# A change to a kernel

A Trainium2 kernel in Tile. Each change is traced through the code before it is run; then its result is given, and at the end why.

## The inputs

From the reference program:

~~~python
D_MODEL = 1024
BATCH = 1
SEQ = 512
DEPTH = 1
CONV_DIM = 512
CONV_WIDTH = 31
GLA_HEADS = 4
GLA_DK = 128
GLA_DV = 256
GLA_LOWRANK = 16
GLA_TAU = 16.0
GLA_CHUNK = 64
QK_DIM = GLA_HEADS * GLA_DK
V_DIM = GLA_HEADS * GLA_DV
N_BRANCH = 2
N_GROUPS = 4
EXPERTS_PER_GROUP = 8
N_EXPERTS = N_GROUPS * EXPERTS_PER_GROUP
TOP_K = 2
D_EXPERT = 512
EPS = 1e-6
N_MOD = 6
IN_SIZES = (2 * CONV_DIM, QK_DIM, QK_DIM, V_DIM, V_DIM, GLA_LOWRANK, N_BRANCH * D_MODEL)
IN_DIM = 2 * CONV_DIM + 2 * QK_DIM + 2 * V_DIM + GLA_LOWRANK + N_BRANCH * D_MODEL
kernel_name = "hybrid_conv_gla_hmoe_adaln_block"
_drawn_inputs = setup_inputs
def setup_inputs(seed: int = 0) -> dict:
    key = jax.random.key(seed)
    ks = jax.random.split(key, 32)
    f32 = jnp.float32
    L, D = DEPTH, D_MODEL
    def nrm(k, shape, scale):
        return jax.random.normal(k, shape, f32) * scale
    def gain(k, shape):
        return 1.0 + 0.05 * jax.random.normal(k, shape, f32)
    return {
        "x": jax.random.normal(ks[0], (BATCH, SEQ, D), f32),
        "c": jax.random.normal(ks[1], (BATCH, D), f32),
        "w_ada": nrm(ks[2], (L, D, N_MOD * D), 0.5 * D ** -0.5),
        "b_ada": nrm(ks[3], (L, N_MOD * D), 0.02),
        "g_norm1": gain(ks[4], (L, D)),
        "w_in": nrm(ks[5], (L, D, IN_DIM), D ** -0.5),
        "w_dw": nrm(ks[6], (L, CONV_WIDTH, 1, CONV_DIM), CONV_WIDTH ** -0.5),
        "b_dw": nrm(ks[7], (L, CONV_DIM), 0.02),
        "g_conv_ln": gain(ks[8], (L, CONV_DIM)),
        "b_conv_ln": nrm(ks[9], (L, CONV_DIM), 0.02),
        "w_conv_pw": nrm(ks[10], (L, CONV_DIM, D), CONV_DIM ** -0.5),
        "b_conv_pw": nrm(ks[11], (L, D), 0.02),
        "w_a2": nrm(ks[12], (L, GLA_LOWRANK, QK_DIM), GLA_LOWRANK ** -0.5),
        "b_a2": nrm(ks[13], (L, QK_DIM), 0.02),
        "g_gla_norm": gain(ks[14], (L, V_DIM)),
        "w_gla_o": nrm(ks[15], (L, V_DIM, D), V_DIM ** -0.5),
        "w_out": nrm(ks[16], (L, D, D), D ** -0.5),
        "g_norm2": gain(ks[17], (L, D)),
        "w_router_g": nrm(ks[18], (L, D, N_GROUPS), D ** -0.5),
        "b_router_g": nrm(ks[19], (L, N_GROUPS), 0.01),
        "w_router_e": nrm(ks[20], (L, D, N_EXPERTS), D ** -0.5),
        "b_router_e": nrm(ks[21], (L, N_EXPERTS), 0.01),
        "w1": nrm(ks[22], (L, N_EXPERTS, D, D_EXPERT), D ** -0.5),
        "w3": nrm(ks[23], (L, N_EXPERTS, D, D_EXPERT), D ** -0.5),
        "w2": nrm(ks[24], (L, N_EXPERTS, D_EXPERT, D), D_EXPERT ** -0.5),
        "w_ada_f": nrm(ks[25], (D, 2 * D), 0.5 * D ** -0.5),
        "b_ada_f": nrm(ks[26], (2 * D,), 0.02),
        "g_final": gain(ks[27], (D,)),
    }
def setup_inputs(seed=0):
    import zlib
    import numpy as np
    out = dict(_drawn_inputs(seed))
    spreads = {}
    factors = {'b_ada': 3.148,
     'g_norm1': 4.174,
     'b_dw': 8.0,
     'g_conv_ln': 6.823,
     'b_conv_ln': 23.778,
     'b_conv_pw': 23.677,
     'b_a2': 8.0,
     'g_gla_norm': 7.477,
     'g_norm2': 3.353,
     'b_router_g': 8.0,
     'b_router_e': 31.064}
    for name, (base, spread) in spreads.items():
        noise = np.random.default_rng([zlib.crc32(name.encode()), seed]).standard_normal(out[name].shape)
        drawn = base * np.exp(spread * noise) if base else spread * noise
        out[name] = __import__('jax').numpy.asarray(drawn.astype(out[name].dtype))
    for name, factor in factors.items():
        out[name] = (out[name] * factor).astype(out[name].dtype)
    return out
~~~

## The kernel

This version passes the check below. Parts that the changes do not touch are left out, as marked.

~~~python
from contextlib import ExitStack
import concourse.bass as bass
import concourse.tile as tile
from concourse import mybir
from concourse._compat import with_exitstack
from concourse.masks import make_identity
F32 = mybir.dt.float32
F32R = mybir.dt.float32r
BF16 = mybir.dt.bfloat16
I32 = mybir.dt.int32
U32 = mybir.dt.uint32
AF = mybir.ActivationFunctionType
ALU = mybir.AluOpType
PSUM = bass.MemoryType.PSUM
P = 128
S = 512
D = 1024
ND = D // P
NT = S // P
# ... lines 20 to 22 left out
H = 4
# ... lines 24 to 27 left out
NG = 4
EPG = 8
NE = NG * EPG
NR = NG + NE
NP = NE // 2
# ... lines 33 to 43 left out
CW = 256
LO_EVERY, LO_V = 2, 1
@with_exitstack
def kernel_body(ctx: ExitStack, tc: tile.TileContext, a, dbg=None):
    nc = tc.nc
    V, A, G, T, SY = nc.vector, nc.scalar, nc.gpsimd, nc.tensor, nc.sync
    def tt(out, in0, in1, op):
        V.tensor_tensor(out, in0, in1, op=op)
    def stt(out, in0, scalar, in1, op0, op1):
        V.scalar_tensor_tensor(out, in0, scalar, in1, op0=op0, op1=op1)
    def split(src, hi, lo):
        A.copy(hi, src)
        tt(lo, src, hi.bitcast(F32), ALU.subtract)
    cp = ctx.enter_context(tc.tile_pool(name="cp", bufs=1))
    ps = ctx.enter_context(tc.tile_pool(name="ps", bufs=1, space=PSUM))
    ctx.enter_context(tc.manual_schedule(engines={mybir.EngineType.SP}))
# ... lines 60 to 65 left out
    def tl(tag, name, shape=None, dt=F32):
        n, w = LOW.get(tag) or HIGH[tag]
        return (plo if tag in LOW else pa).tile([P, w] if shape is None else list(shape), dt, tag=tag, bufs=n, name=name)
    def bank(tag, name):
        n = {"mm": 4, "tr": 2, "g": 2}[tag]
        return ps.tile([P, 512], F32, tag=tag, bufs=n, name=name)
# ... lines 72 to 107 left out
    ident = cp.tile([P, P], F32, name="ident")
# ... lines 109 to 130 left out
    V.tensor_scalar(iota128, ii, 1.0, None, op0=ALU.add)
# ... lines 132 to 150 left out
    pt = bank("tr", "pt_c1")
    T.transpose(pt[:, 0:32], rows1, ident[0:32, 0:32])
    V.tensor_copy(cols1, pt[:, 0:32])
    cact = cp.tile([P, ND], F32, name="cact")
# ... lines 155 to 157 left out
    for t in range(NT):
        junk = tl("sr", f"junk{t}")
        A.activation(junk, xin[t], AF.Square, accum_out=ssx[:, t:t + 1])
    A.activation(rx, ssx, AF.Sqrt, bias=epsc, scale=1.0 / D)
# ... lines 162 to 164 left out
    uhi = cp.tile([P, ND, S], F32R, tag="U", bufs=2, name="uhi")
    ulo = cp.tile([P, ND, S], F32R, tag="U", bufs=2, name="ulo")
# ... lines 167 to 175 left out
    def passes(mm, o, ahi, alo, bhi, blo, first, last):
        mm(o, ahi, bhi, start=first, stop=False)
        mm(o, ahi, blo, start=False, stop=False)
        mm(o, alo, bhi, start=False, stop=last)
    for j in range(ND):
# ... lines 181 to 183 left out
        for k in range(ND):
# ... lines 185 to 187 left out
            else:
                stt(ac, w, cact[:, k:k + 1], ac, ALU.mult, ALU.add)
        px = bank("tr", f"px{j}")
        for t in range(NT):
            T.transpose(px[:, t * P:(t + 1) * P], xin[t][:, j * P:(j + 1) * P], ident)
        pc = bank("tr", f"pc{j}")
        for g in range(2):
            T.matmul(pc[:, g:g + 1], ac[:, g * P:(g + 1) * P], ones[:, 0:1], start=True, stop=True)
        ab = pa.tile([P, 2], F32, tag="ab", bufs=2, name=f"ab{j}")
        tt(ab, pc[:, 0:2], cols1[:, 8 + j:8 + j + 9:8], ALU.add)
        amul = pa.tile([P, 1], F32, tag="amul", bufs=2, name=f"amul{j}")
        stt(amul, ab[:, 1:2], 1.0, cols1[:, 24 + j:25 + j], ALU.add, ALU.mult)
        uf = tl("qk", f"uf{j}")
        A.activation(uhi[:, j, :], px, AF.Identity, bias=ab[:, 0:1], scale=amul)
        A.activation(uf, px, AF.Identity, bias=ab[:, 0:1], scale=amul)
        G.tensor_tensor(ulo[:, j, :], uf, uhi[:, j, :].bitcast(F32), op=ALU.subtract)
        whi = tl("hi", f"whi0_{j}", (P, 2, CW), F32R)
        wlo = tl("lo", f"wlo0_{j}", (P, 2, CW), F32R)
        A.copy(whi, wst[j])
        G.tensor_tensor(wlo, wst[j], whi.bitcast(F32), op=ALU.subtract)
        prods = [(acc0[i], whi[:, i // 2, i % 2 * P:(i % 2 + 1) * P], wlo[:, i // 2, i % 2 * P:(i % 2 + 1) * P]) for i in range(4)]
        prods.append((pa1, wa1h[:, j, :], wa1l[:, j, :]))
        for o, wh, wl in prods:
            T.matmul(o, wh, uhi[:, j, :], start=(j == 0), stop=False)
            T.matmul(o, wl, uhi[:, j, :], start=False, stop=False)
        for o, wh, wl in prods:
            T.matmul(o, wh, ulo[:, j, :], start=False, stop=(j == ND - 1))
    background, rate = [], [0]
    turn = [0]
    def low_part(lo, raw, hi):
        turn[0] += 1
        (V if turn[0] % LO_EVERY < LO_V else G).tensor_tensor(lo, raw, hi.bitcast(F32), op=ALU.subtract)
# ... lines 220 to 222 left out
    def after(ins, other):
        tc.add_manual_dep(raw_ins(ins), raw_ins(other).name, NOSYNC, reason="order")
    class stream:
        def __init__(self):
            self.first = True
        def mm(self, *args, **kw):
            ins = T.matmul(*args, **kw)
            if self.first and chain[0] is not None:
# ... lines 231 to 235 left out
    def piece(src, name):
        shape = list(src.shape)
        raw = tl("raw", "raw" + name, shape)
        SY.dma_start(raw, src)
        hi = tl("hi", "hi" + name, shape, F32R)
        lo = tl("lo", "lo" + name, shape, F32R)
        with tc.high_priority():
            A.copy(hi, raw)
            low_part(lo, raw, hi)
        for _ in range(rate[0]):
            if background:
                background.pop(0)()
        return hi, lo
    def feature_tile(w, f, uh, ul, evac, name):
        n = w.shape[1]
        so = stream()
        hi, lo = piece(w[:, :, f * P:(f + 1) * P], f"{name}{f}")
        o = bank("mm", f"fm{name}{f}")
        for k in range(n):
            passes(so.mm, o, hi[:, k, :], lo[:, k, :], uh(k), ul(k), k == 0, k == n - 1)
        so.end()
        evac(o)
    def feature_major(off, evac):
        for i in range(CW // P):
            feature_tile(w_in[:, :, off:off + CW], i, lambda k: uhi[:, k, :], lambda k: ulo[:, k, :],
                         lambda o, i=i: evac(i, o), f"w{off}_")
    def token_major(off, evac):
        so = stream()
        os = [bank("mm", f"tm{off}_{q}") for q in range(2)]
        for kh in range(2):
            hi, lo = piece(w_in[:, 4 * kh:4 * kh + 4, off:off + CW], f"w{off}_{kh}")
            for t in range(NT):
                oh = os[t // 2][:, (t % 2) * CW:(t % 2 + 1) * CW]
                us = slice(t * P, (t + 1) * P)
                for kk in range(4):
                    k = 4 * kh + kk
                    passes(so.mm, oh, uhi[:, k, us], ulo[:, k, us], hi[:, kk, :], lo[:, kk, :],
                           k == 0 and t % 2 == 0, k == ND - 1 and t % 2 == 1)
        so.end()
        for q in range(2):
            evac(q, os[q].rearrange("p (t f) -> p t f", t=2))
    cols2 = pa.tile([P, WID * NC], F32, name="cols2")
    pt = bank("tr", "pt_c2")
    T.transpose(pt[:, 0:WID * NC], rows2, ident[0:WID * NC, 0:WID * NC])
    V.tensor_scalar(cols2, pt[:, 0:WID * NC], 0.5, None, op0=ALU.mult)
    cols3 = plo.tile([P, 28], F32, name="cols3")
    pt = bank("tr", "pt_c3")
    T.transpose(pt[:, 0:28], rows3, ident[0:28, 0:28])
    V.tensor_copy(cols3, pt[:, 0:28])
    gq = plo.tile([P, ND], F32, name="gq")
    V.tensor_scalar(gq, cols3[:, 20:28], 0.25, None, op0=ALU.mult)
    bpwh = plo.tile([P, ND], F32, name="bpwh")
# ... lines 288 to 290 left out
    def conv_taps(ct):
        wc = lambda w: cols2[:, w * NC + ct:w * NC + ct + 1]
        V.tensor_scalar(y[ct], z[ct], wc(WID - 1), cols3[:, ct:ct + 1], op0=ALU.mult, op1=ALU.add)
        for w in range(WID - 2, -1, -1):
            s = WID - 1 - w
            stt(y[ct][:, s:], z[ct][:, 0:S - s], wc(w), y[ct][:, s:], ALU.mult, ALU.add)
    def gate(ct, pz, pg):
        sg = tl("tmp", f"sg{ct}")
        A.activation(sg, pg, AF.Tanh, scale=0.5)
        stt(z[ct], sg, 1.0, pz, ALU.add, ALU.mult)
    gate(0, acc0[0], acc0[2])
    gate(1, acc0[1], acc0[3])
    held = {}
# ... lines 304 to 309 left out
    split(a1, a1h, a1l)
    wa2h, wa2l = tl("yc", "wa2h", dt=F32R), tl("yc", "wa2l", dt=F32R)
    split(wa2, wa2h, wa2l)
    ez = [tl("sr", f"ez{i}", (P, 2, S)) for i in range(2)]
    mz = [tl("sr", f"mz{i}", (P, 2, S)) for i in range(2)]
    for t in range(NT):
        pz = bank("g", f"pz{t}")
        us = slice(t * P, (t + 1) * P)
        passes(T.matmul, pz, a1h[:, us], a1l[:, us], wa2h, wa2l, True, True)
# ... lines 319 to 322 left out
    for i in range(2):
        ln = A.activation(ez[i], ez[i], AF.Ln, bias=1.0)
        after(ln, exp)
        tt(mz[i], mz[i], ez[i], ALU.subtract)
    for t in range(NT):
        lgp = bank("g", f"lgp{t}")
        for h in range(H):
            T.matmul(lgp[:, h * P:(h + 1) * P], mz[t // 2][:, t % 2, h * P:(h + 1) * P], tri, start=True, stop=True)
# ... lines 331 to 334 left out
    def ev_q(base):
        def ev(i, o):
            for t in range(NT):
                A.activation(qb[t][:, base + i, :], o[:, t * P:(t + 1) * P], AF.Copy, scale=QSCALE)
        return ev
    def ev_k(base):
        def ev(i, o):
            for t in range(NT):
                A.copy(kb[t][:, base + i, :], o[:, t * P:(t + 1) * P])
# ... lines 344 to 350 left out
    def scores(t):
        b = held["b", t]
        at = tl("attn", f"attn{t}", (P, H, P))
        attn[t] = at
        pd = bank("g", f"pd{t}")
        for h in range(H):
            T.matmul(pd[:, h * P:(h + 1) * P], kb[t][:, h, :], qb[t][:, h, :], start=True, stop=True)
        tt(at, pd.rearrange("p (h i) -> p h i", h=H), ident.unsqueeze(1).to_broadcast([P, H, P]), ALU.mult)
        bf = b.rearrange("p h i -> p (h i)")
        kf = kb[t].rearrange("p h i -> p (h i)")
        qf = qb[t].rearrange("p h i -> p (h i)")
        for l in range(7):
            s = 1 << l
            m = H * P // (2 * s)
            half = lambda x: x.rearrange("p (m g s) -> p m g s", g=2, s=s)
            dd = tl("dd", f"dd{t}_{l}")
            ref = half(bf)[:, :, 0, s - 1:s].to_broadcast([P, m, s])
            tt(half(dd)[:, :, 0, :], ref, half(bf)[:, :, 0, :], ALU.subtract)
            tt(half(dd)[:, :, 1, :], half(bf)[:, :, 1, :], ref, ALU.subtract)
            A.activation(dd, dd, AF.Exp)
            mm = tl("mm", f"m{t}_{l}", (P, H, P))
            mf = mm.rearrange("p h i -> p (h i)")
            tt(half(mf)[:, :, 0, :], half(dd)[:, :, 0, :], half(kf)[:, :, 0, :], ALU.mult)
            tt(half(mf)[:, :, 1, :], half(dd)[:, :, 1, :], half(qf)[:, :, 1, :], ALU.mult)
            pl = bank("g", f"pl{t}_{l}")
# ... lines 376 to 388 stand in the diff
        def ev_v(q, o, c=c):
            for g in range(2):
                A.copy(vt[2 * q + g][:, c * CW:(c + 1) * CW], o[:, g, :])
        token_major(OFF_V + c * CW, ev_v)
    scores(0)
    scores(1)
    for c in range(4):
        def ev_r(q, o, c=c):
            th = tl("tmp", f"th{c}_{q}", (P, 2, CW))
            A.activation(th, o, AF.Tanh, scale=0.5)
            for g in range(2):
                stt(sr[2 * q + g][:, c * CW:(c + 1) * CW], th[:, g, :], 1.0, o[:, g, :], ALU.add, ALU.mult)
        token_major(OFF_R + c * CW, ev_r)
    st = pa.tile([P, H, DV], F32, name="st")
    def block(t):
        b = held["b", t]
        at = attn[t]
        po = [bank("tr", f"po{t}_{i}") for i in range(2)]
        if t > 0:
            eb = tl("eb", f"eb{t}", (P, H, P))
            A.activation(eb, b, AF.Exp)
            tt(eb, eb, qb[t], ALU.mult)
        for h in range(H):
            oh = po[h // 2][:, (h % 2) * DV:(h % 2 + 1) * DV]
            T.matmul(oh, at[:, h, :], vt[t][:, h * DV:(h + 1) * DV], start=True, stop=(t == 0))
            if t > 0:
                T.matmul(oh, eb[:, h, :], st[:, h, :], start=False, stop=True)
        if t + 1 < NT:
            kd = tl("kd", f"kd{t}", (P, H, P))
            tt(kd, b[:, :, P - 1:P].to_broadcast([P, H, P]), b, ALU.subtract)
            A.activation(kd, kd, AF.Exp)
            tt(kd, kd, kb[t], ALU.mult)
            pk = bank("g", f"pk{t}")
            for h in range(H):
                T.transpose(pk[:, h * P:(h + 1) * P], kd[:, h, :], ident)
            kt = tl("kt", f"kt{t}", (P, H, P))
            A.copy(kt.rearrange("p h i -> p (h i)"), pk)
            el = pa.tile([P, H], F32, tag="el", bufs=1, name=f"el{t}")
            A.activation(el, b[:, :, P - 1], AF.Exp)
            for i in range(2):
                pst = bank("g", f"pst{t}_{i}")
                for g in range(2):
                    h = 2 * i + g
                    T.matmul(pst[:, g * DV:(g + 1) * DV], kt[:, h, :], vt[t][:, h * DV:(h + 1) * DV], start=True, stop=True)
                    if t == 0:
                        V.tensor_copy(st[:, h, :], pst[:, g * DV:(g + 1) * DV])
                    else:
                        stt(st[:, h, :], st[:, h, :], el[:, h:h + 1], pst[:, g * DV:(g + 1) * DV], ALU.mult, ALU.add)
        so = pa.tile([P, H], F32, tag="so", bufs=2, name=f"so{t}")
        for h in range(H):
            jk = tl("tmp", f"jk{t}_{h}", (P, DV))
            A.activation(jk, po[h // 2][:, (h % 2) * DV:(h % 2 + 1) * DV], AF.Square, accum_out=so[:, h:h + 1])
        A.activation(so, so, AF.Sqrt, bias=epsc, scale=1.0 / DV)
        V.reciprocal(so, so)
        for h in range(H):
            fs = slice(h * DV, (h + 1) * DV)
            stt(sr[t][:, fs], po[h // 2][:, (h % 2) * DV:(h % 2 + 1) * DV], so[:, h:h + 1], sr[t][:, fs], ALU.mult, ALU.mult)
    for t in range(NT):
        block(t)
        if t + 2 < NT:
            scores(t + 2)
    oh = []
    for k in range(ND):
        if k < 4:
            x = tl("v", f"ohl{k}", (P, 2, S), F32R)
            oh.append((x[:, 0, :], x[:, 1, :]))
        else:
            oh.append((tl("qk", f"ohi{k}", dt=F32R), tl("qk", f"olo{k}", dt=F32R)))
        pt = bank("tr", f"pot{k}")
        for t in range(NT):
            T.transpose(pt[:, t * P:(t + 1) * P], sr[t][:, k * P:(k + 1) * P], ident)
# ... lines 460 to 501 stand in the diff
                cs = slice(i * 512, (i + 1) * 512)
                o = bank("tr", f"pr_{name}{i}")
                with tc.high_priority():
                    T.matmul(o, ones, acc[:, cs], start=True, stop=True)
                if gain is None:
# ... lines 507 to 520 stand in the diff
    s1 = tl("tmp", "csum")
    G.tensor_tensor(s1, y[0], y[1], op=ALU.add)
    G.tensor_tensor(s1, s1, y[2], op=ALU.add)
    G.tensor_tensor(s1, s1, y[3], op=ALU.add)
    pmean = bank("tr", "pmean")
    T.matmul(pmean, onesc, s1, start=True, stop=True)
    for ct in range(NC):
        tt(y[ct], y[ct], pmean, ALU.subtract)
    s2 = tl("tmp", "csq")
    A.activation(s2, y[0], AF.Square)
    for ct in range(1, NC):
        q = tl("tmp", f"sq{ct}")
        A.activation(q, y[ct], AF.Square)
        G.tensor_tensor(s2, s2, q, op=ALU.add)
    pvar = bank("tr", "pvar")
    T.matmul(pvar, onesc, s2, start=True, stop=True)
    rstd = tl("tmp", "rstd")
    A.activation(rstd, pvar, AF.Sqrt, bias=epsc)
    V.reciprocal(rstd, rstd)
    yhi, ylo = [], []
    for ct in range(NC):
        tt(y[ct], y[ct], rstd, ALU.mult)
        A.activation(y[ct], y[ct], AF.Silu, bias=cols3[:, 8 + ct:9 + ct], scale=cols3[:, 4 + ct:5 + ct])
        yhi.append(tl("zy", f"yhi{ct}", dt=F32R))
        ylo.append(tl("zy", f"ylo{ct}", dt=F32R))
        split(y[ct], yhi[ct], ylo[ct])
    yc = []
    for c in range(4):
        def ev_g0(i, o, c=c):
# ... lines 550 to 556 stand in the diff
        for i in range(2):
            f = 2 * c + i
            so = stream()
            o = bank("mm", f"pw{f}")
            ws = slice(i * P, (i + 1) * P)
            for k in range(NC):
                passes(so.mm, o, hi[:, k, ws], lo[:, k, ws], yhi[k], ylo[k], k == 0, k == NC - 1)
            so.end()
            q = tl("tmp", f"ypw{f}")
            A.activation(q, o, AF.Identity, bias=bpwh[:, f:f + 1], scale=0.5)
            stt(yc[f], yc[f], 1.0, q, ALU.add, ALU.mult)
    th1 = []
    for c in range(4):
        def ev_g1(i, o, c=c):
            th1.append(tl("zy", f"th1_{2 * c + i}"))
            A.activation(th1[-1], o, AF.Tanh, scale=0.5)
        feature_major(OFF_G + D + c * CW, ev_g1)
    w_go = a["w_gla_o"][0].rearrange("(k p) f -> p k f", p=P)
    mhi = cp.tile([P, ND, S], F32R, tag="U", bufs=2, name="mhi")
    mlo = cp.tile([P, ND, S], F32R, tag="U", bufs=2, name="mlo")
    def ev_m(f):
        def ev(o):
            stt(th1[f], th1[f], 1.0, o, ALU.add, ALU.mult)
            tt(yc[f], yc[f], th1[f], ALU.add)
            split(yc[f], mhi[:, f, :], mlo[:, f, :])
        return ev
    for f in range(ND):
        feature_tile(w_go, f, lambda k: oh[k][0], lambda k: oh[k][1], ev_m(f), "go")
    rate[0] = len(background)
    while background:
# ... lines 587 to 621 stand in the diff
        pl = bank("g", f"plg{name}")
# ... lines 623 to 646 stand in the diff
        tt(sq, ss2[:, t, 0:1], ss2[:, t, 1:2], ALU.add)
        A.activation(r2[:, t:t + 1], sq, AF.Sqrt, bias=epsc, scale=1.0 / D)
        V.reciprocal(r2[:, t:t + 1], r2[:, t:t + 1])
        lg = sm("lg", NG + NR)
        V.memset(lg[:, 0:NG], -BIG)
        stt(lg[:, NG:NG + NR], logits(f"t{t}"), r2[:, t:t + 1], const, ALU.mult, ALU.add)
        lm = sm("lm", NE)
        V.memset(lm, -BIG)
        gm = sm("gm", 8)
        V.max(out=gm, in_=lg[:, 0:2 * NG])
        gi = sm("gi", 8, U32)
        V.max_index(out=gi, in_max=gm, in_values=lg[:, 0:2 * NG])
        gf = sm("gf", 1)
        V.tensor_copy(gf, gi[:, 0:1])
        mk = sm("mk", NE, U32)
        V.tensor_scalar(mk, grp, gf, None, op0=ALU.is_equal)
        V.copy_predicated(lm, mk, lg[:, 2 * NG:2 * NG + NE])
        em = sm("em", 8)
        V.max(out=em, in_=lm)
        ei = sm("ei", 8, U32)
        V.max_index(out=ei, in_max=em, in_values=lm)
        ef = sm("ef", 2)
        V.tensor_scalar(ef, ei[:, 0:2], 1.0, None, op0=ALU.add)
        oh0 = sm("oh0", NE)
        V.tensor_scalar(oh0, iota128[:, 0:NE], ef[:, 0:1], None, op0=ALU.is_equal)
        oh1 = sm("oh1", NE)
        V.tensor_scalar(oh1, iota128[:, 0:NE], ef[:, 1:2], None, op0=ALU.is_equal)
        tt(ohs[:, t, :], oh0, oh1, ALU.add)
        pp = bank("g", f"pp{t}")
        for q in range(t):
            T.matmul(pp[:, 0:NE], onesb, ohs[:, q, :], start=(q == 0), stop=False)
        T.matmul(pp[:, 0:NE], strict, ohs[:, t, :], start=(t == 0), stop=True)
        ok = sm("ok", NE)
        stt(ok, pp[:, 0:NE], float(CAP), ohs[:, t, :], ALU.is_lt, ALU.mult)
        d = sm("d", NE)
        tt(d, pp[:, 0:NE], halves, ALU.add)
        tt(d, d, ok, ALU.mult)
        tt(sp[:, t, :], d[:, 0:NP], d[:, NP:NE], ALU.max)
        V.tensor_copy(posf[:, t, :], pp[:, 0:NE])
        ng = sm("ng", 1)
        V.tensor_scalar(ng, gm[:, 0:1], -1.0, None, op0=ALU.mult)
        eg = sm("eg", NG)
        sg = sm("sg", 1)
        A.activation(eg, lg[:, NG:2 * NG], AF.Exp, bias=ng, accum_out=sg)
        dv = sm("dv", 1)
        tt(dv, em[:, 1:2], em[:, 0:1], ALU.subtract)
        ed = sm("ed", 1)
        A.activation(ed, dv, AF.Exp)
        den = sm("den", 1)
        stt(den, ed, 1.0, sg, ALU.add, ALU.mult)
        w0 = sm("w0", 1)
        V.reciprocal(w0, den)
        w1 = sm("w1", 1)
        tt(w1, w0, ed, ALU.mult)
# ... lines 701 to 731 stand in the diff
        V.tensor_scalar(d, posf, base, None, op0=ALU.subtract)
        ok = px.tile([P, NT, NE], F32, tag="s_ok", name="s_ok" + name)
        V.tensor_scalar(ok, d, 0.0, None, op0=ALU.is_ge)
        tt(ok, ok, ohs, ALU.mult)
        lt = px.tile([P, NT, NE], F32, tag="s_lt", name="s_lt" + name)
        V.tensor_scalar(lt, d, float(CAP), None, op0=ALU.is_lt)
        tt(ok, ok, lt, ALU.mult)
# ... lines 739 to 792 stand in the diff
            pw = bank("g", f"pw{name}{q}")
            for t in range(NT):
                T.matmul(pw[:, 0:1], sel2[:, t, q * P:(q + 1) * P].bitcast(F32), cols(q)[1][:, t], start=(t == 0), stop=(t == NT - 1))
            w = wk("wsl", f"wsl{name}{q}", [P, 1])
            V.tensor_copy(w, pw[:, 0:1])
            ws.append(w)
            pt = bank("tr", f"pbk{name}{q}")
            for t in range(NT):
                T.transpose(pt[:, t * P:(t + 1) * P], sel2[:, t, q * P:(q + 1) * P].bitcast(F32), ident)
            b = wk("back", f"back{name}{q}", [P, S], F32R)
# ... lines 803 to 817 stand in the diff
                    A.activation(s1, o, AF.Silu)
                else:
                    tt(s1, s1, o, ALU.mult)
            pt = bank("tr", f"pht{name}{q}")
            for f in range(4):
# ... lines 823 to 839 stand in the diff
                for c in range(2):
                    for t in range(NT):
                        o = bank("mm", f"pc{name}{t}{c}{q}")
                        cs = slice(c * 512, (c + 1) * 512)
                        for z in qs:
                            for i in range(2):
# ... lines 846 to 854 stand in the diff
        slots("m")
        with tc.For_i(0, NP) as p:
            spc = px.tile([P, NT, 1], F32, tag="spc", name="spc")
# ... lines 858 to 869 stand in the diff
        tt(r3[:, t:t + 1], ss3[:, t, 0:1], ss3[:, t, 1:2], ALU.add)
        A.activation(r3[:, t:t + 1], r3[:, t:t + 1], AF.Sqrt, bias=epsc, scale=1.0 / D)
        V.reciprocal(r3[:, t:t + 1], r3[:, t:t + 1])
        for c in range(2):
            cs = slice(c * 512, (c + 1) * 512)
            stt(o[:, cs], hx[:, t, cs], r3[:, t:t + 1], afr[:, cs], ALU.mult, ALU.mult)
            (V if c == 0 else G).tensor_tensor(o[:, cs], o[:, cs], bfr[:, cs], op=ALU.add)
        SY.dma_start(a["out"][0, t * P:(t + 1) * P, :], o)
_INS = ["x", "c", "w_ada", "b_ada", "g_norm1", "w_in", "w_dw", "b_dw", "g_conv_ln", "b_conv_ln",
        "w_conv_pw", "b_conv_pw", "w_a2", "b_a2", "g_gla_norm", "w_gla_o", "w_out", "g_norm2",
        "w_router_g", "b_router_g", "w_router_e", "b_router_e", "w1", "w3", "w2",
        "w_ada_f", "b_ada_f", "g_final"]
def kernel(**inputs):
    import numpy as np
    import concourse.bacc as bacc
    from concourse.bass_utils import run_bass_kernel_spmd
    nc = bacc.Bacc("TRN2", target_bir_lowering=False, num_devices=1, dynamic_dma_scratch_size=1024)
    arrays, aps = {}, {}
    for name in _INS:
        v = np.ascontiguousarray(inputs[name])
        arrays[f"in_{name}"] = v
        aps[name] = nc.dram_tensor(f"in_{name}", v.shape, mybir.dt.from_np(v.dtype), kind="ExternalInput").ap()
    aps["out"] = nc.dram_tensor("out_0", (1, S, D), F32, kind="ExternalOutput").ap()
# ... lines 893 to 896 left out
~~~

## The check

Each version is built for the chip and then run in the instruction-level simulator with its race detector on. The run must end, and the outputs must be finite and agree with the reference within bounds. A version can fail by a data race, a semaphore race, a deadlock, NaN or inf, wrong values, a read of memory that it has not written, or a refusal by the build. The simulator fills memory that was never written with NaN and refuses most reads of bytes that still belong to an earlier tile. Tile gives a tile its slot at its first write; tiles of one tag take their slots in the order in which the code first writes them, while other ready work may be reordered; a deadlock over slots is found when the kernel is built. The race detector takes semaphore waits and drains, with what follows from them, as order. Queue order serves between TensorE's matmuls and transposes, except in the row-tile case below; on another engine it does not order a compute instruction's write after an earlier compute instruction's read, whatever the distance. It also counts as data races, when nothing orders them, two engines on one PSUM bank and 32-partition quadrant, reads included; two matmuls from different row tiles of one tiling mode into one bank and quadrant; and two Pool instructions in which different Q7 cores both read or both write the same 16 partitions, the cores being counted from each operand's start partition. A wait on an engine's compute instruction covers its earlier compute instructions. Most reads of SBUF or PSUM bytes last written under another tensor's name are refused, padding included.

## Change 1, to the kernel above

~~~diff
--- before.py
+++ after.py
@@ -376,13 +376,6 @@
             for h in range(H):
                 T.matmul(pl[:, h * P:(h + 1) * P], mm[:, h, :], mm[:, h, :], start=True, stop=True)
             V.copy_predicated(at, masks[l].unsqueeze(1).to_broadcast([P, H, P]), pl.rearrange("p (h i) -> p h i", h=H))
-    wr = cp.tile([P, ND, 64], F32, name="wr")
-    V.memset(wr, 0.0)
-    SY.dma_start(wr[:, :, 0:NG], a["w_router_g"][0].rearrange("(k p) e -> p k e", p=P))
-    SY.dma_start(wr[:, :, NG:NR], a["w_router_e"][0].rearrange("(k p) e -> p k e", p=P))
-    br = cp.tile([P, NR], F32, name="br")
-    SY.dma_start(br[:, 0:NG], a["b_router_g"].partition_broadcast(P).rearrange("p o e -> p (o e)"))
-    SY.dma_start(br[:, NG:NR], a["b_router_e"].partition_broadcast(P).rearrange("p o e -> p (o e)"))
     vt = [tl("v", f"v{t}") for t in range(NT)]
     sr = [tl("sr", f"sr{t}") for t in range(NT)]
     for c in range(4):
@@ -460,42 +453,42 @@
         A.activation(oh[k][0], pt, AF.Copy, scale=gq[:, k:k + 1])
         stt(oh[k][1], pt, gq[:, k:k + 1], oh[k][0].bitcast(F32), ALU.mult, ALU.subtract)
     pa_stack.close()
-    right = lambda n: tc.tile_pool(name=n, bufs=1, side="right", reuse_waits="tile")
-    prow = ctx.enter_context(right("prow"))
-    ga2r, bfr, afr = (prow.tile([P, D], F32, name=n) for n in ("ga2r", "bfr", "afr"))
-    pw_stack = ExitStack()
-    regions = {n: pw_stack.enter_context(right("pw" + n)) for n in ("rows", "wo0", "acc", "raw")}
-    def w4(region, tag, name, n=1, shape=(P, D), dt=F32):
-        return regions[region].tile(list(shape), dt, tag=tag, bufs=n, name=name)
+    pr = ctx.enter_context(tc.tile_pool(name="pr", bufs=1, side="right", reuse_waits="tile"))
+    ga2r, bfr, afr = (pr.tile([P, D], F32, name=n) for n in ("ga2r", "bfr", "afr"))
+    SLOTS = {"rows": 2, "wo0": 2, "wo1": 2, "raw8": 2}
+    def big(tag, name, shape, dt=F32):
+        return pr.tile(list(shape), dt, tag=tag, bufs=SLOTS[tag], name=name)
+    rows_ab = big("rows", "rows_ab", (P, 2, D))
+    rows_gs = big("rows", "rows_gs", (P, 2, D))
+    a2r, b2r, ga1r = rows_ab[:, 0], rows_ab[:, 1], rows_gs[:, 0]
     w_o = a["w_out"][0].rearrange("(k p) f -> p k f", p=P)
     wo = {}
-    def load_wo(c, k2):
-        raw = w4("raw", "raw", f"woraw{c}{k2}", 3, (P, 2, 512))
-        SY.dma_start(raw, w_o[:, 2 * k2:2 * k2 + 2, c * 512:(c + 1) * 512])
-        hi = w4(f"wo{c}", "h", f"wohi{c}{k2}", ND // 2, (P, 2, 512), F32R)
-        lo = w4(f"wo{c}", "l", f"wolo{c}{k2}", ND // 2, (P, 2, 512), F32R)
-        A.copy(hi, raw)
-        low_part(lo, raw, hi)
-        wo[c, 2 * k2] = hi[:, 0, :], lo[:, 0, :]
-        wo[c, 2 * k2 + 1] = hi[:, 1, :], lo[:, 1, :]
+    def load_wo(c, k4):
+        raw = big("raw8", f"woraw{c}{k4}", (P, 4, 512))
+        SY.dma_start(raw, w_o[:, 4 * k4:4 * k4 + 4, c * 512:(c + 1) * 512])
+        for i in range(2):
+            w = big(f"wo{i}", f"wo{c}{k4}{i}", (P, 2, 2, 512), F32R)
+            A.copy(w[:, 0], raw[:, 2 * i:2 * i + 2])
+            low_part(w[:, 1], raw[:, 2 * i:2 * i + 2], w[:, 0])
+            for e in range(2):
+                wo[c, 4 * k4 + 2 * i + e] = w[:, 0, e], w[:, 1, e]
     w_af = a["w_ada_f"].rearrange("(k p) f -> p k f", p=P)
     def ada_row(out, src, col, bias, gain, name):
-        state = {}
-        def step(k):
-            if k == 0:
-                state["acc"] = w4("acc", "acc", f"acc_{name}", 1)
-            acc = state["acc"]
-            w = w4("raw", "raw", f"aw_{name}{k}", 3)
-            SY.dma_start(w, src[:, k, col:col + D])
-            if k == 0:
-                V.tensor_scalar(acc, w, cact[:, 0:1], None, op0=ALU.mult)
-            else:
-                stt(acc, w, cact[:, k:k + 1], acc, ALU.mult, ALU.add)
+        acc = rows_gs[:, 1]
+        def step(k2):
+            w = big("raw8", f"aw_{name}{k2}", (P, 2, D))
+            SY.dma_start(w, src[:, 2 * k2:2 * k2 + 2, col:col + D])
+            for e in range(2):
+                k = 2 * k2 + e
+                if k == 0:
+                    V.tensor_scalar(acc, w[:, e], cact[:, 0:1], None, op0=ALU.mult)
+                else:
+                    stt(acc, w[:, e], cact[:, k:k + 1], acc, ALU.mult, ALU.add)
         def finish():
-            acc = state["acc"]
-            bt = w4("raw", "raw", f"bias_{name}", 3)
-            SY.dma_start(bt[0:1, :], bias)
-            tt(acc[0:1, :], acc[0:1, :], bt[0:1, :], ALU.add)
+            bt = tl("tmp", f"bias_{name}", (P, D // 2))
+            for i in range(2):
+                SY.dma_start(bt[32 * i:32 * i + 1, :], bias[:, i * 512:(i + 1) * 512])
+                tt(acc[0:1, i * 512:(i + 1) * 512], acc[0:1, i * 512:(i + 1) * 512], bt[32 * i:32 * i + 1, :], ALU.add)
             if gain is not None:
                 SY.dma_start(out, gain.partition_broadcast(P).rearrange("p o e -> p (o e)"))
             for i in range(2):
@@ -507,14 +500,13 @@
                     A.copy(out[:, cs], o)
                 else:
                     stt(out[:, cs], o, 1.0, out[:, cs], ALU.add, ALU.mult)
-        return [lambda k=k: step(k) for k in range(ND)] + [finish]
-    ga1r, a2r, b2r = (w4("rows", n, n) for n in ("ga1r", "a2r", "b2r"))
+        return [lambda k=k: step(k) for k in range(ND // 2)] + [finish]
     b_ada = lambda g: a["b_ada"][0:1, g * D:(g + 1) * D]
     b_af = a["b_ada_f"].rearrange("(o f) -> o f", o=1)
     background += ada_row(a2r, w_ada, 4 * D, b_ada(4), a["g_norm2"][0:1, :], "a2")
     background += ada_row(b2r, w_ada, 3 * D, b_ada(3), None, "b2")
     background += ada_row(ga1r, w_ada, 2 * D, b_ada(2), None, "ga1")
-    background += [lambda k2=k2: load_wo(0, k2) for k2 in range(ND // 2)]
+    background += [lambda k4=k4: load_wo(0, k4) for k4 in range(2)]
     background += ada_row(ga2r, w_ada, 5 * D, b_ada(5), None, "ga2")
     background += ada_row(bfr, w_af, 0, b_af[:, 0:D], None, "bf")
     background += ada_row(afr, w_af, D, b_af[:, D:2 * D], a["g_final"].rearrange("(o f) -> o f", o=1), "af")
@@ -550,7 +542,7 @@
             yc.append(tl("yc", f"yc{2 * c + i}"))
             A.activation(yc[-1], o, AF.Tanh, scale=0.5)
         feature_major(OFF_G + c * CW, ev_g0)
-    rate[0] = 3
+    rate[0] = 2
     w_pw = a["w_conv_pw"][0].rearrange("(k p) f -> p k f", p=P)
     for c in range(4):
         hi, lo = piece(w_pw[:, :, c * CW:(c + 1) * CW], f"pw{c}")
@@ -587,35 +579,44 @@
         background.pop(0)()
     plo_stack.close()
     pb = ctx.enter_context(tc.tile_pool(name="pb", bufs=1, reuse_waits="tile"))
-    u2hi = pb.tile([P, NT, D], F32R, name="u2hi")
-    u2lo = pb.tile([P, NT, D], F32R, name="u2lo")
     hx = pb.tile([P, NT, D], F32, name="hx")
-    for n in ("late", "wo1"):
-        regions[n] = pw_stack.enter_context(tc.tile_pool(name="pw" + n, bufs=1, reuse_waits="tile"))
-    for k2 in range(ND // 2):
-        load_wo(1, k2)
+    ohs = pb.tile([P, NT, NE], BF16, name="ohs")
+    comb = pb.tile([P, NT, NE], F32, name="comb")
+    posf = pb.tile([P, NT, NE], F32, name="posf")
+    sp = pb.tile([P, NT, NP], F32, name="sp")
+    wp = pb.tile([P, NT, NP], F32, name="wp")
+    ss2 = pb.tile([P, NT, 2], F32, name="ss2")
+    r2 = pb.tile([P, NT], F32, name="r2")
+    NW = 8
+    pslab = ctx.enter_context(tc.tile_pool(name="pslab", bufs=1, reuse_waits="tile"))
+    plate_stack = ExitStack()
+    plate = plate_stack.enter_context(tc.tile_pool(name="plate", bufs=1, reuse_waits="tile"))
+    def late(tag, name, n=1, shape=(P, 512), dt=F32):
+        return plate.tile(list(shape), dt, tag=tag, bufs=n, name=name)
+    for k4 in range(2):
+        load_wo(1, k4)
+    wr = late("wr", "wr", 1, (P, ND, 64))
+    V.memset(wr, 0.0)
+    SY.dma_start(wr[:, :, 0:NG], a["w_router_g"][0].rearrange("(k p) e -> p k e", p=P))
+    SY.dma_start(wr[:, :, NG:NR], a["w_router_e"][0].rearrange("(k p) e -> p k e", p=P))
+    br = late("br", "br", 1, (P, NR))
+    SY.dma_start(br[:, 0:NG], a["b_router_g"].partition_broadcast(P).rearrange("p o e -> p (o e)"))
+    SY.dma_start(br[:, NG:NR], a["b_router_e"].partition_broadcast(P).rearrange("p o e -> p (o e)"))
+    const = late("const", "const", 1, (P, NR))
     for t in range(NT):
         SY.dma_start(hx[:, t, :], a["x"][0, t * P:(t + 1) * P, :])
-    ohs = cp.tile([P, NT, NE], BF16, name="ohs")
-    comb = cp.tile([P, NT, NE], F32, name="comb")
-    posf = cp.tile([P, NT, NE], F32, name="posf")
-    sp = cp.tile([P, NT, NP], F32, name="sp")
-    wp = cp.tile([P, NT, NP], F32, name="wp")
-    ss2 = cp.tile([P, NT, 2], F32, name="ss2")
-    r2 = cp.tile([P, NT], F32, name="r2")
-    const = cp.tile([P, NR], F32, name="const")
     half_logits = {}
     def logits_half(row, c, name):
         pt = bank("tr", f"pu{name}{c}")
         for k in range(4):
-            T.transpose(pt[:, k * P:(k + 1) * P], row[:, (4 * c + k) * P:(4 * c + k + 1) * P], ident)
-        u2t = w4("late", "u2t", f"u2t{name}{c}", 2, (P, 4, P))
+            T.transpose(pt[:, k * P:(k + 1) * P], row[:, k * P:(k + 1) * P], ident)
+        u2t = late("u2t", f"u2t{name}{c}", 2, (P, 4, P))
         A.copy(u2t.rearrange("p k i -> p (k i)"), pt)
         pl = bank("g", f"pl{name}{c}")
         for k in range(4):
             e = k % 2
             T.matmul(pl[64 * e:64 * e + 64, 0:P], wr[:, 4 * c + k, :], u2t[:, k, :], start=(k < 2), stop=(k >= 2), tile_position=(0, 64 * e))
-        lh = w4("late", "lh", f"lh{name}{c}", 8, (P, P))
+        lh = late("lh", f"lh{name}{c}", 8, (P, P))
         V.tensor_copy(lh, pl[:, 0:P])
         half_logits[name, c] = lh
     def logits(name):
@@ -623,24 +624,21 @@
         for c in range(2):
             T.matmul(pl[:, 0:NR], half_logits[name, c], fold, start=(c == 0), stop=(c == 1))
         return pl[:, 0:NR]
-    v2 = {}
-    def out_half(t, c):
+    def out_pass(o, t, c, k):
         us = slice(t * P, (t + 1) * P)
-        o = bank("mm", f"wo{t}_{c}")
+        passes(T.matmul, o, mhi[:, k, us], mlo[:, k, us], wo[c, k][0], wo[c, k][1], k == 0, k == ND - 1)
+    def out_half(o, t, c):
         cs = slice(c * 512, (c + 1) * 512)
-        for k in range(ND):
-            passes(T.matmul, o, mhi[:, k, us], mlo[:, k, us], wo[c, k][0], wo[c, k][1], k == 0, k == ND - 1)
-        tmp = w4("late", "tmp", f"wot{t}_{c}", 2, (P, 512))
+        tmp = late("tmp", f"wot{t}_{c}", 2)
         tt(tmp, o, ga1r[:, cs], ALU.mult)
         tt(hx[:, t, cs], hx[:, t, cs], tmp, ALU.add)
-        if c == 0:
-            v2[t] = w4("late", "v2", f"v2_{t}", NT)
-        tt(v2[t][:, cs], hx[:, t, cs], a2r[:, cs], ALU.mult)
-        junk = w4("late", "tmp", f"sq2_{t}_{c}", 2, (P, 512))
+        v2 = late("v2", f"v2_{t}_{c}", 2)
+        tt(v2, hx[:, t, cs], a2r[:, cs], ALU.mult)
+        junk = late("tmp", f"sq2_{t}_{c}", 2)
         A.activation(junk, hx[:, t, cs], AF.Square, accum_out=ss2[:, t, c:c + 1])
-        logits_half(v2[t], c, f"t{t}")
+        logits_half(v2, c, f"t{t}")
     def small(n, w, name, dt=F32):
-        return regions["late"].tile([P, w], dt, tag="r_" + n, bufs=2, name=f"r_{n}{name}")
+        return late("r_" + n, f"r_{n}{name}", 2, (P, w), dt)
     def route(t):
         sm = lambda n, w, dt=F32: small(n, w, str(t), dt)
         sq = sm("sq", 1)
@@ -701,31 +699,42 @@
         V.tensor_scalar(comb[:, t, :], oh0, w0, None, op0=ALU.mult)
         stt(comb[:, t, :], oh1, w1, comb[:, t, :], ALU.mult, ALU.add)
         tt(wp[:, t, :], comb[:, t, 0:NP], comb[:, t, NP:NE], ALU.add)
-        stt(v2[t], v2[t], r2[:, t:t + 1], b2r, ALU.mult, ALU.add)
-        split(v2[t], u2hi[:, t, :], u2lo[:, t, :])
+        us = slice(t * P, (t + 1) * P)
+        for c in range(2):
+            cs = slice(c * 512, (c + 1) * 512)
+            v2 = late("v2", f"u2_{t}_{c}", 2)
+            stt(v2, hx[:, t, cs], r2[:, t:t + 1], a2r[:, cs], ALU.mult, ALU.mult)
+            tt(v2, v2, b2r[:, cs], ALU.add)
+            split(v2.rearrange("p (k i) -> p k i", k=4), mhi[:, 4 * c:4 * c + 4, us], mlo[:, 4 * c:4 * c + 4, us])
     for c in range(2):
-        logits_half(b2r, c, "b")
+        logits_half(b2r[:, c * 512:(c + 1) * 512], c, "b")
     tt(const, logits("b"), br, ALU.add)
-    for t in range(NT):
-        out_half(t, 0)
-    for t in range(NT):
-        out_half(t, 1)
+    o = [bank("mm", f"wo{t}_0") for t in range(NT)]
+    for k in range(ND):
+        for t in range(NT):
+            out_pass(o[t], t, 0, k)
+    for t in range(NT):
+        out_half(o[t], t, 0)
+    for t in range(NT):
+        o = bank("mm", f"wo{t}_1")
+        for k in range(ND):
+            out_pass(o, t, 1, k)
+        out_half(o, t, 1)
         route(t)
     pcn = bank("g", "pcn")
     for t in range(NT):
         T.matmul(pcn[:, 0:NE], onesb, ohs[:, t, :], start=(t == 0), stop=(t == NT - 1))
-    mx = cp.tile([P, 1], F32, name="mx")
+    mx = pb.tile([P, 1], F32, name="mx")
     V.tensor_reduce(mx, pcn[:, 0:NE], mybir.AxisListType.X, ALU.max)
-    lv = cp.tile([P, 8], F32, name="lv")
+    lv = pb.tile([P, 8], F32, name="lv")
     V.tensor_scalar(lv, lvs, mx, None, op0=ALU.is_lt)
-    nl = cp.tile([P, 1], F32, name="nl")
+    nl = pb.tile([P, 1], F32, name="nl")
     V.tensor_reduce(nl, lv, mybir.AxisListType.X, ALU.add)
-    nli = cp.tile([P, 1], I32, name="nli")
+    nli = pb.tile([P, 1], I32, name="nli")
     V.tensor_copy(nli, nl)
-    pw_stack.close()
+    plate_stack.close()
     px = ctx.enter_context(tc.tile_pool(name="px", bufs=1, reuse_waits="tile"))
-    pslab = ctx.enter_context(right("pslab"))
-    base = cp.tile([P, 1], F32, name="base")
+    base = pb.tile([P, 1], F32, name="base")
     V.memset(base, 0.0)
     def slots(name):
         d = px.tile([P, NT, NE], F32, tag="s_d", name="s_d" + name)
@@ -739,54 +748,56 @@
         tt(d, d, halves.unsqueeze(1).to_broadcast([P, NT, NE]), ALU.add)
         tt(d, d, ok, ALU.mult)
         tt(sp, d[:, :, 0:NP], d[:, :, NP:NE], ALU.max)
-    WORK = {"sel2": (1, 1024), "xt": (2, 2048), "back": (3, 512), "wsl": (4, 1), "s1": (2, 512), "ht": (2, 512),
-            "o": (2, 1024), "ohl": (2, 2048)}
+    WORK = {"sel2": (1, 1024), "back": (3, 512), "wsl": (4, 1), "s1": (2, 512), "ht": (2, 512), "o": (2, 512)}
     def wk(tag, name, shape, dt=F32):
         return px.tile(list(shape), dt, tag=tag, bufs=WORK[tag][0], name=name)
-    NW = 8
-    order = ["ohl", "ohl", "xt"]
-    ring = ["x"] * NW + ["u"] * 4
+    order = ["slab"] * NW + ["raw8"] * 2 + ["wo0"] * 2 + ["wo1"] * 2
+    ring = ["slab"] * NW + ["raw8"] * 2 + ["wo0"] * 2
     count = [0]
-    whole = [None]
     def half_slab(shape, name):
         i = count[0]
         count[0] += 1
-        if i < len(order):
-            return wk(order[i], name, shape)
-        if ring[(i - len(order)) % len(ring)] == "x":
+        tag = order[i] if i < len(order) else ring[(i - len(order)) % len(ring)]
+        if tag == "slab":
             return pslab.tile(list(shape), F32, tag="slab", bufs=NW, name=name)
-        if whole[0] is None:
-            w = cp.tile([P, 2] + list(shape[1:]), F32, tag="U", bufs=2, name=name)
-            whole[0] = w[:, 1]
-            return w[:, 0]
-        w, whole[0] = whole[0], None
-        return w
-    def slab(src, by_rows, name):
-        n, w = src.shape[1:]
-        parts = []
-        for i in range(2):
-            part = src[:, i * n // 2:(i + 1) * n // 2, :] if by_rows else src[:, :, i * w // 2:(i + 1) * w // 2]
-            parts.append((half_slab(part.shape, f"{name}_{i}"), part))
-        return parts
-    def load(parts):
-        for tile_, part in parts:
-            SY.dma_start(tile_, part)
-        return [p[0] for p in parts]
-    def experts(n, cols, wts, name, one_by_one=False):
+        return big(tag, name, shape)
+    def loads(wts, name):
+        todo = []
+        for m in ("w1", "w3"):
+            todo += [((m, e, i), wts(m, e)[:, 4 * i:4 * i + 4, :]) for e in range(2) for i in range(2)]
+        todo += [(("w2", e, i), wts("w2", e)[:, :, i * 512:(i + 1) * 512]) for i in range(2) for e in range(2)]
+        got = {}
+        def step(key, src):
+            got[key] = half_slab(src.shape, f"{name}{key[0]}{key[1]}{key[2]}")
+            SY.dma_start(got[key], src)
+        return got, [lambda key=key, src=src: step(key, src) for key, src in todo]
+    def experts(n, cols, wts, name, early=False, one_by_one=False):
         NSL = n * P
         sel2 = wk("sel2", "sel2" + name, [P, NT, 2 * P], F32R)
-        for q in range(n):
-            for t in range(NT):
+        for t in range(NT):
+            for q in range(n):
                 V.tensor_scalar(sel2[:, t, q * P:(q + 1) * P], iota128, cols(q)[0][:, t], None, op0=ALU.is_equal)
-        xt = wk("xt", "xt" + name, [P, ND, 2 * P])
-        for kk in range(ND // 2):
-            o = bank("tr", f"gx{name}{kk}")
+        xt = big("rows", "xt" + name, [P, ND, 2 * P])
+        gx = lambda kk: bank("mm" if early else "tr", f"gx{name}{kk}")
+        def gather(o, kk, t):
             for k2 in range(2):
                 k = 2 * kk + k2
+                us = slice(t * P, (t + 1) * P)
+                for u in (mhi, mlo):
+                    T.matmul(o[:, k2 * 256:k2 * 256 + NSL], u[:, k, us], sel2[:, t, 0:NSL],
+                             start=(t == 0 and k2 == 0 and u is mhi), stop=(t == NT - 1 and k2 == 1 and u is mlo))
+        if early:
+            os = [gx(kk) for kk in range(ND // 2)]
+            for t in range(NT):
+                for kk in range(ND // 2):
+                    gather(os[kk], kk, t)
+        for kk in range(ND // 2):
+            if early:
+                o = os[kk]
+            else:
+                o = gx(kk)
                 for t in range(NT):
-                    for u in (u2hi, u2lo):
-                        T.matmul(o[:, k2 * 256:k2 * 256 + NSL], u[:, t, k * P:(k + 1) * P], sel2[:, t, 0:NSL],
-                                 start=(t == 0 and u is u2hi), stop=(t == NT - 1 and u is u2lo))
+                    gather(o, kk, t)
             A.copy(xt[:, 2 * kk:2 * kk + 2, 0:NSL], o.rearrange("p (k s) -> p k s", k=2)[:, :, 0:NSL])
         back, ws, res = [], [], []
         for q in range(n):
@@ -803,15 +814,12 @@
             A.copy(b, pt)
             back.append(b)
         for q in range(n):
-            w1 = [load(slab(wts(q, "w1", e), True, f"w1{name}{q}{e}")) for e in range(2)]
-            w3 = [load(slab(wts(q, "w3", e), True, f"w3{name}{q}{e}")) for e in range(2)]
-            w2 = [slab(wts(q, "w2", e), False, f"w2{name}{q}{e}") for e in range(2)]
-            w2 = [load([w2[0][c], w2[1][c]]) for c in range(2)]
-            for m, w in (("a", w1), ("b", w3)):
+            w = wts(q)
+            for m, wn in (("a", "w1"), ("b", "w3")):
                 o = bank("g", f"h{m}{name}{q}")
                 for k in range(ND):
                     for e in range(2):
-                        T.matmul(o[64 * e:64 * e + 64, :], xt[:, k, q * P + 64 * e:q * P + 64 * e + 64], w[e][k // 4][:, k % 4, :],
+                        T.matmul(o[64 * e:64 * e + 64, :], xt[:, k, q * P + 64 * e:q * P + 64 * e + 64], w[wn, e, k // 4][:, k % 4, :],
                                  start=(k == 0), stop=(k == ND - 1), tile_position=(0, 64 * e))
                 if m == "a":
                     s1 = wk("s1", f"s1{name}{q}", [P, DE])
@@ -823,17 +831,17 @@
                 T.transpose(pt[:, f * P:(f + 1) * P], s1[:, f * P:(f + 1) * P], ident)
             ht = wk("ht", f"ht{name}{q}", [P, 4, P])
             A.copy(ht.rearrange("p f s -> p (f s)"), pt)
-            ob = wk("o", f"o{name}{q}", [P, D])
-            ohl = wk("ohl", f"ohl{name}{q}", [P, 2, D], F32R)
+            ohl = big("wo1", f"ohl{name}{q}", [P, 2, D], F32R)
             for c in range(2):
                 o = bank("mm", f"po{name}{q}{c}")
                 cs = slice(c * 512, (c + 1) * 512)
                 for f in range(4):
                     for e in range(2):
-                        T.matmul(o[64 * e:64 * e + 64, :], ht[:, f, 64 * e:64 * e + 64], w2[c][e][:, f, :],
+                        T.matmul(o[64 * e:64 * e + 64, :], ht[:, f, 64 * e:64 * e + 64], w["w2", e, c][:, f, :],
                                  start=(f == 0), stop=(f == 3), tile_position=(0, 64 * e))
-                stt(ob[:, cs], o, ws[q], ga2r[:, cs], ALU.mult, ALU.mult)
-                split(ob[:, cs], ohl[:, 0, cs], ohl[:, 1, cs])
+                ob = wk("o", f"o{name}{q}{c}", [P, 512])
+                stt(ob, o, ws[q], ga2r[:, cs], ALU.mult, ALU.mult)
+                split(ob, ohl[:, 0, cs], ohl[:, 1, cs])
             res.append(ohl)
             if one_by_one or q == n - 1:
                 qs = [q] if one_by_one else list(range(n))
@@ -846,9 +854,16 @@
                                 T.matmul(o, back[z][:, t * P:(t + 1) * P], res[z][:, i, cs],
                                          start=(z == qs[0] and i == 0), stop=(z == qs[-1] and i == 1))
                         tt(hx[:, t, cs], hx[:, t, cs], o, ALU.add)
+    pair_weights = lambda p: (lambda m, e: a[m][0, p + NP * e].rearrange("(k p) f -> p k f", p=P))
+    gots, todo = zip(*[loads(pair_weights(p), f"p{p}_") for p in range(NP)])
+    todo = [step for steps in todo for step in steps]
+    def weights(p):
+        while todo and count[0] < 12 * (p + 1) + 2:
+            todo.pop(0)()
+        return gots[p]
     for g in range(NP // 2):
         experts(2, lambda q: (sp[:, :, 2 * g + q:2 * g + q + 1], wp[:, :, 2 * g + q:2 * g + q + 1]),
-                lambda q, m, e: a[m][0, 2 * g + q + NP * e].rearrange("(k p) f -> p k f", p=P), f"g{g}_", g == NP // 2 - 1)
+                lambda q: weights(2 * g + q), f"g{g}_", g == 0, g == NP // 2 - 1)
     more = nc.values_load(nli[0:1, 0:1], min_val=0, max_val=7)
     with tc.For_i(0, more):
         V.tensor_scalar(base, base, float(CAP), None, op0=ALU.add)
@@ -858,12 +873,14 @@
             V.tensor_copy(spc, sp[:, :, bass.ds(p, 1)])
             wpc = px.tile([P, NT, 1], F32, tag="wpc", name="wpc")
             V.tensor_copy(wpc, wp[:, :, bass.ds(p, 1)])
-            experts(1, lambda q: (spc, wpc),
-                    lambda q, m, e: a[m][0, bass.ds(p + NP * e, 1)].rearrange("e (k p) f -> p (e k) f", p=P), "m_")
-    ss3 = cp.tile([P, NT, 2], F32, name="ss3")
-    r3 = cp.tile([P, NT], F32, name="r3")
-    for t in range(NT):
-        o = wk("o", f"out{t}", (P, D))
+            got, steps = loads(lambda m, e: a[m][0, bass.ds(p + NP * e, 1)].rearrange("e (k p) f -> p (e k) f", p=P), "m_")
+            for step in steps:
+                step()
+            experts(1, lambda q: (spc, wpc), lambda q: got, "m_")
+    ss3 = pb.tile([P, NT, 2], F32, name="ss3")
+    r3 = pb.tile([P, NT], F32, name="r3")
+    for t in range(NT):
+        o = big("rows", f"out{t}", (P, D))
         for c in range(2):
             cs = slice(c * 512, (c + 1) * 512)
             A.activation(o[:, cs], hx[:, t, cs], AF.Square, accum_out=ss3[:, t, c:c + 1])
~~~

### Trace

1. Hunks in order.
 - The early `wr`/`br` loads are removed; they return later in pool `plate`.
 - Pool `pr` replaces the regions. Its tags in `SLOTS` are `rows`, `wo0`, `wo1` and `raw8`, two slots each. `rows_ab` holds a2r and b2r; `rows_gs` holds ga1r and acc.
 - `load_wo` works on four k at a time, on `raw8`, `wo0` and `wo1`.
 - `ada_row` takes two k per step. Its bias row goes through a `tmp` tile on partitions 0 and 32.
 - `rate[0]` becomes 2.
 - `pb`, `pslab` and `plate` replace the `cp` tiles. `wr`, `br` and `const` are in `plate`.
 - The half logits work on 512 columns. The output projection runs k outermost for c=0. `route` writes u2 into mhi/mlo.
 - The expert slabs get a new order and ring. `xt` moves to `rows`, `ohl` to `wo1`, and gather has one start per bank.
 - `weights(p)` reads ahead; the loop body loads 12 slabs; the output tiles use `rows`.

2. Tile sizes. `raw8` tiles are (P,4,512) or (P,2,D): 2048 words each. `wo` is (2,2,512) = 2048, `ohl` 2·1024 = 2048, `xt` 8·256 = 2048. The w2 slab is 4 blocks by 512 columns, again 2048. Output tiles of 1024 words fit a `rows` slot. The total over pools cannot be formed, since the widths of the left-out tables are not printed.

3. `load_wo(0,0)` and `load_wo(0,1)` fill `wo0` and `wo1`, two tiles each. Does `load_wo(1,0)`, coded before the c=0 matmuls, block them? Its DMA needs only a `raw8` slot. Its `A.copy(w[:, 0], ...)` waits until `out_pass(o[t], t, 0, k)` has used k=0,1 for all four t. Those matmuls need mhi and the c=0 weights, both earlier. On SP, after the two raw loads come wr, br and hx, none waiting on the c=1 copies. No cycle.

4. The c=0 pass holds four `mm` banks, the tag's count. Each is released by `tt(tmp, o, ga1r...)`, after which `wo{t}_1` gets one. In `lh` there are 8 slots for ten tiles: the two "b" halves end at `tt(const, logits("b"), br...)`, and each t's pair ends at `route(t)`. That suffices.

5. u2 in mhi. `split(v2.rearrange("p (k i) -> p k i", k=4), mhi[:, 4c:4c+4, us], ...)` puts token rows on partitions and feature block k at columns us. Tile's access tracking orders these writes after the c=0 and c=1 reads of the same us, because `route(t)` follows `out_pass(o, t, 1, 7)` in code. The gather's `u[:, k, us]` then has tokens on partitions and 128 features free, as the contraction with `sel2[:, t]` needs. The value hx·r2·a2r + b2r equals the old formula.

6. Gather flags. In one bank, k2=0 uses columns 0:256 and k2=1 uses 256:512. `start=(t == 0 and k2 == 0 and u is mhi)` fires once. The Trainium skill's PSUM page says that first_mm clears the bits over the whole bank in its quadrants, and that a later matmul without it overwrites where the bit is clear. So the first k2=1 matmul overwrites and the later ones add. Correct for NSL 256 and 128.

7. Slabs. `weights(0)` runs while count < 14: items 0–7 to slab, 8–9 to raw8, 10–11 to wo0, 12–13 (pair 1's w1, e=0) to wo1. Then `ohl` of q=0 wants a `wo1` slot. Does it wait for itself? Item 12 is released by pair 1's first `ha` matmuls. Those need items 12–15, and 14 and 15 go to slab slots freed by pair 0's w1 matmuls. q=0's `po` matmuls hold two of the four `mm` banks and its two `ob` tiles fill tag `o`, but `ha` of q=1 uses bank `g` and none of these. `ha` can therefore be issued first, and the slots come free.

8. A middle trip: `weights(2)` takes items 26–37, that is slab for 26–33, raw8 for 34–35, wo0 for 36–37. The predecessors of 36–37 are items 24–25, read by pair 2's w1. At the end p=15 finds 192 items. In the loop, (192−14)%12 = 10, giving wo0 twice, slab eight times and raw8 twice: twelve different slots. No collision.

9. `rows`: the first write is to `rows_gs` (acc, by `step(0)`), the second to `rows_ab`. `xt` of group 0 waits for the end of the routing or of ga1r; neither depends on xt. Sharing acc across six rows only serialises them by tracked dependencies.

10. The bias row. `bt[32 * i:32 * i + 1, :]` is DMA-written at partition 0 for i=0 and 32 for i=1. Then comes `tt(acc[0:1, ...], acc[0:1, ...], bt[32 * i:32 * i + 1, :], ALU.add)`. For i=0 both inputs start at partition 0. For i=1, in0 is `rows_gs` at partition 0 and in1 is `bt` at partition 32; both are SBUF and `tt` is `V.tensor_tensor`. Is that operand pair legal?

11. The Trainium skill's VectorE page says that the compiler back end compares the start partitions of the SBUF inputs of `tensor_tensor` and refuses the instruction with NCC_IBIR297 when they differ. Here they are 0 and 32. The replaced line used `bt[0:1, :]`, so it did not meet this rule. Tile orders later Vector instructions that could hang behind such an instruction, which closes the hang but does not change the operands. All six rows reach this line, since `finish` is appended for each. On the printed lines the build meets an illegal operand pair.

12. Remaining places. `wr` is memset whole and then partly overwritten by DMA in tracked order, so columns 36–63 are zero when read. `br` and `const` are complete before `route`. The loop's `got` is filled before `experts` uses it. `lv`, `nl` and `base` only change pool.

13. Weighing. Slots, flags and layouts close. The one open fault is the i=1 add with inputs at partitions 0 and 32. It is certain on every schedule and is met at build, before any run. The remaining doubt is whether the build applies the back end's test or accepts the instruction with Tile's added waits. The forecast is a refusal by the build.

Verdict before the run: the build refuses it (chance of passing: 27 in 100).

### Result

The version passed the check.

## Why change 1 passed

A near version deadlocked:

~~~text
DeadlockException: Deadlock detected!
Tile sel2g2__5466 (needed by I-5467, InstTensorScalarPtr from kernel.py::780) is waiting for a slot of tag 'sel2' of pool 'px' (bufs=1); all of that tag's slots are held by sel2g1__5118.
Tile w1g0_10_1_4976 (needed by I-4978, InstDMACopy from kernel.py::773) is waiting for a slot of tag 'wo1' of pool 'pr' (bufs=2); all of that tag's slots are held by ohlg0_0_4948, w1g0_10_0_4975.
If the tiles on a line above must be live at the same time, raise bufs= for their tag or give some of them another tag.
  line 905, in kernel: with tile.TileContext(nc) as tc:
~~~

From that version to this one (the hunks that bear on the fault; 2 others are left out):

~~~diff
--- before.py
+++ after.py
@@ -762,15 +762,14 @@
             return pslab.tile(list(shape), F32, tag="slab", bufs=NW, name=name)
         return big(tag, name, shape)
-    def slab(src, by_rows, name):
-        n, w = src.shape[1:]
-        parts = []
-        for i in range(2):
-            part = src[:, i * n // 2:(i + 1) * n // 2, :] if by_rows else src[:, :, i * w // 2:(i + 1) * w // 2]
-            parts.append((half_slab(part.shape, f"{name}_{i}"), part))
-        return parts
-    def load(parts):
-        for tile_, part in parts:
-            SY.dma_start(tile_, part)
-        return [p[0] for p in parts]
+    def loads(wts, name):
+        todo = []
+        for m in ("w1", "w3"):
+            todo += [((m, e, i), wts(m, e)[:, 4 * i:4 * i + 4, :]) for e in range(2) for i in range(2)]
+        todo += [(("w2", e, i), wts("w2", e)[:, :, i * 512:(i + 1) * 512]) for i in range(2) for e in range(2)]
+        got = {}
+        def step(key, src):
+            got[key] = half_slab(src.shape, f"{name}{key[0]}{key[1]}{key[2]}")
+            SY.dma_start(got[key], src)
+        return got, [lambda key=key, src=src: step(key, src) for key, src in todo]
     def experts(n, cols, wts, name, early=False, one_by_one=False):
         NSL = n * P
@@ -816,13 +815,10 @@
             back.append(b)
         for q in range(n):
-            w1 = [load(slab(wts(q, "w1", e), True, f"w1{name}{q}{e}")) for e in range(2)]
-            w3 = [load(slab(wts(q, "w3", e), True, f"w3{name}{q}{e}")) for e in range(2)]
-            w2 = [slab(wts(q, "w2", e), False, f"w2{name}{q}{e}") for e in range(2)]
-            w2 = [load([w2[0][c], w2[1][c]]) for c in range(2)]
-            for m, w in (("a", w1), ("b", w3)):
+            w = wts(q)
+            for m, wn in (("a", "w1"), ("b", "w3")):
                 o = bank("g", f"h{m}{name}{q}")
                 for k in range(ND):
                     for e in range(2):
-                        T.matmul(o[64 * e:64 * e + 64, :], xt[:, k, q * P + 64 * e:q * P + 64 * e + 64], w[e][k // 4][:, k % 4, :],
+                        T.matmul(o[64 * e:64 * e + 64, :], xt[:, k, q * P + 64 * e:q * P + 64 * e + 64], w[wn, e, k // 4][:, k % 4, :],
                                  start=(k == 0), stop=(k == ND - 1), tile_position=(0, 64 * e))
                 if m == "a":
@@ -859,7 +855,14 @@
                                          start=(z == qs[0] and i == 0), stop=(z == qs[-1] and i == 1))
                         tt(hx[:, t, cs], hx[:, t, cs], o, ALU.add)
+    pair_weights = lambda p: (lambda m, e: a[m][0, p + NP * e].rearrange("(k p) f -> p k f", p=P))
+    gots, todo = zip(*[loads(pair_weights(p), f"p{p}_") for p in range(NP)])
+    todo = [step for steps in todo for step in steps]
+    def weights(p):
+        while todo and count[0] < 12 * (p + 1) + 2:
+            todo.pop(0)()
+        return gots[p]
     for g in range(NP // 2):
         experts(2, lambda q: (sp[:, :, 2 * g + q:2 * g + q + 1], wp[:, :, 2 * g + q:2 * g + q + 1]),
-                lambda q, m, e: a[m][0, 2 * g + q + NP * e].rearrange("(k p) f -> p k f", p=P), f"g{g}_", g == 0, g == NP // 2 - 1)
+                lambda q: weights(2 * g + q), f"g{g}_", g == 0, g == NP // 2 - 1)
     more = nc.values_load(nli[0:1, 0:1], min_val=0, max_val=7)
     with tc.For_i(0, more):
~~~

The riskiest place is tag `wo1` of pool `pr`, with two slots, shared by expert weights and by `ohl = big("wo1", ...)`. Slab items 12 and 13, pair 1's first w1 halves, go there. `ohlg0_0` is held until the combine under `if one_by_one or q == n - 1`, which needs pair 1's result.

The near version requested pair 1's weights only when the q loop reached q=1, after q=0's `ohl`. The first-write order in `wo1` was therefore `ohlg0_0`, `w1g0_10_0`, `w1g0_10_1`. The message names exactly this: `w1g0_10_1` waits, and `ohlg0_0` and `w1g0_10_0` hold both slots. Pair 1 cannot run without the waiting half, so the combine never frees `ohlg0_0`. The `sel2` line is likely a consequence: the stall leaves `sel2g1` held.

Here `while todo and count[0] < 12 * (p + 1) + 2` makes `weights(0)` issue 14 loads, so both halves are written before `ohlg0_0`. `ohlg0_0` then waits for pair 1's `ha` matmuls, which need nothing from `ohlg0_0`. Items 14 and 15 use slab slots freed by pair 0's w1. The deciding rule, first writes per tag in code order, comes from the stated check; the message shows the resulting cycle.

On a chip. No chip run of this version is shown, and a pass in the simulator leaves that open.

The trace in hindsight. Step 11 went wrong. It took the back end's NCC_IBIR297 test to refuse `tt(acc[0:1, ...], acc[0:1, ...], bt[32 * i:32 * i + 1, :], ALU.add)`. The operands were read correctly: for i=1 the inputs start at partitions 0 and 32, and the passing version still contains that add. The result shows that this check does not refuse it.

The Trainium skill's VectorE page assigns the refusal to the compiler back end. It was assumed, unchecked, that this test refuses this pair. Step 11's own remark that Tile adds waits behind such an instruction presupposes that Tile accepts it. Step 13 stated this doubt and still ranked the refusal first.

Step 7 traced the real danger correctly, down to which matmuls free item 12, and steps 7 and 8 recount correctly.

To carry over. When weights and results share a tag, list the tag's first writes in code order and check that no result held for a later combine stands before a load which that combine needs. Before forecasting a build refusal from a compiler rule, check that the build applies it to such operands.
